# Weights stage: the output-gate half of the modulation computed as a two-row product, with its buffers, ring counts and spill

A Trainium2 kernel in raw Bass, reviewed for correctness before it was run.

## The reference

~~~python
import math
import jax
import jax.numpy as jnp
from jax import lax
import numpy as np
D_MODEL = 1024
BATCH = 1
SEQ = 1024
DEPTH = 2
GRID_W = 64
CTX_LEN = 256
NA_HEADS = 8
NA_HEAD_DIM = 64
NA_W = NA_HEADS * NA_HEAD_DIM
NA_KH = 8
NA_KW = 16
HY_W = 256
HY_ORDER = 2
HY_SHORT = 3
HY_BANDS = 8
HY_EMB = 1 + 2 * HY_BANDS
HY_FFN = 64
HY_FAST_DECAY = 0.3
HY_SLOW_DECAY = 1.5
HY_TARGET = 1e-2
RET_HEADS = 4
RET_HEAD_DIM = 64
RET_W = RET_HEADS * RET_HEAD_DIM
RET_CHUNK = 128
MIX_W = NA_W + HY_W + RET_W
IN_W = 4 * NA_W + 4 * HY_W + 4 * RET_W
ROPE_BASE = 10000.0
EPS = 1e-6
NEG_INF = -1e30
F32 = jnp.float32
kernel_name = 'hybrid_na_hyena_retention_dit_block'
def rms_norm(x, eps=EPS):
    xf = x.astype(F32)
    return (xf * lax.rsqrt(jnp.mean(xf * xf, axis=-1, keepdims=True) + eps)).astype(x.dtype)
def ada_modulation(cond, ada_w, ada_b):
    return jax.nn.silu(cond) @ ada_w + ada_b
def modulate(h, mod, norm_w):
    shift, scale, gate = jnp.split(mod, 3, axis=-1)
    return rms_norm(h) * norm_w * (1 + scale) + shift, gate
def split_projection(u):
    sizes = (3 * NA_W, NA_W, 3 * HY_W, HY_W, 3 * RET_W, RET_W)
    cuts = [int(s) for s in np.cumsum(sizes)[:-1]]
    return jnp.split(u, cuts, axis=-1)
def heads(u, n_heads, head_dim):
    return u.reshape(u.shape[0], u.shape[1], n_heads, head_dim)
def na_queries(u_na, q_gain):
    q = heads(u_na[..., :NA_W], NA_HEADS, NA_HEAD_DIM)
    return rms_norm(q) * q_gain * (NA_HEAD_DIM ** -0.5)
def na_keys_values(u_na, k_gain):
    k = heads(u_na[..., NA_W:2 * NA_W], NA_HEADS, NA_HEAD_DIM)
    v = heads(u_na[..., 2 * NA_W:], NA_HEADS, NA_HEAD_DIM)
    return rms_norm(k) * k_gain, v
def neighborhood_attention(q, k, v, k_ctx, v_ctx, rpb):
    B, L, H, Dh = q.shape
    rows = L // GRID_W
    kh = min(NA_KH, rows)
    r = jnp.arange(rows)
    row_idx = jnp.clip(r - kh // 2, 0, rows - kh)[:, None] + jnp.arange(kh)[None, :]
    cq = jnp.arange(GRID_W)
    ck = jnp.arange(GRID_W)
    col_start = jnp.clip(cq - NA_KW // 2, 0, GRID_W - NA_KW)
    col_ok = (ck[None, :] >= col_start[:, None]) & (ck[None, :] < col_start[:, None] + NA_KW)
    dr = row_idx - r[:, None] + (NA_KH - 1)
    dc = jnp.clip(ck[None, :] - cq[:, None] + (NA_KW - 1), 0, 2 * NA_KW - 2)
    bias = rpb[:, dr[:, None, :, None], dc[None, :, None, :]].astype(F32)
    qg = q.reshape(B, rows, GRID_W, H, Dh)
    kg = k.reshape(B, rows, GRID_W, H, Dh)[:, row_idx]
    vg = v.reshape(B, rows, GRID_W, H, Dh)[:, row_idx]
    s_loc = jnp.einsum('brqhd,brjkhd->bhrqjk', qg, kg).astype(F32) + bias[None]
    s_loc = jnp.where(col_ok[:, None, :], s_loc, NEG_INF)
    s_ctx = jnp.einsum('brqhd,bchd->bhrqc', qg, k_ctx).astype(F32)
    n_loc = kh * GRID_W
    s = jnp.concatenate([s_loc.reshape(B, H, rows, GRID_W, n_loc), s_ctx], axis=-1)
    p = jax.nn.softmax(s, axis=-1).astype(v.dtype)
    p_loc = p[..., :n_loc].reshape(B, H, rows, GRID_W, kh, GRID_W)
    p_ctx = p[..., n_loc:]
    o = jnp.einsum('bhrqjk,brjkhd->brqhd', p_loc, vg) + jnp.einsum('bhrqc,bchd->brqhd', p_ctx, v_ctx)
    return o.reshape(B, L, H * Dh)
def context_attention(q, k, v):
    B, Lc, H, Dh = q.shape
    s = jnp.einsum('bqhd,bkhd->bhqk', q, k).astype(F32)
    p = jax.nn.softmax(s, axis=-1).astype(v.dtype)
    return jnp.einsum('bhqk,bkhd->bqhd', p, v).reshape(B, Lc, H * Dh)
def hyena_filter_spectrum(L, w1, b1, w2, b2, w3, sin_freq):
    t = jnp.linspace(0.0, 1.0, L, dtype=F32)[:, None]
    omega = 2.0 * math.pi * jnp.arange(L, dtype=F32)[:, None] / L
    bands = jnp.linspace(1e-4, HY_BANDS - 1, HY_BANDS, dtype=F32)[None, :]
    z = jnp.concatenate([t, jnp.cos(bands * omega), -jnp.sin(bands * omega)], axis=-1)
    h = jnp.sin(sin_freq[0] * (z @ w1 + b1))
    h = jnp.sin(sin_freq[1] * (h @ w2 + b2))
    h = (h @ w3).astype(F32).reshape(L, HY_ORDER, 2, HY_W)
    deltas = jnp.abs(jnp.linspace(math.log(HY_TARGET) / HY_SLOW_DECAY,
                                  math.log(HY_TARGET) / HY_FAST_DECAY, HY_W, dtype=F32))
    h = h * jnp.exp(-t * deltas)[:, None, None, :]
    h_fwd = h[:, :, 0]
    h_bwd = h[1:, :, 1][::-1]
    filt = jnp.concatenate([h_fwd, jnp.zeros((1, HY_ORDER, HY_W), F32), h_bwd], axis=0)
    filt = filt / jnp.sum(jnp.abs(filt), axis=0, keepdims=True)
    return jnp.fft.rfft(filt, axis=0)
def fft_long_conv(u, filt_f, skip):
    L = u.shape[1]
    uf = u.astype(F32)
    y = jnp.fft.irfft(jnp.fft.rfft(uf, n=2 * L, axis=1) * filt_f[None], n=2 * L, axis=1)[:, :L]
    return (y + uf * skip).astype(u.dtype)
def short_conv(u, w, b):
    L = u.shape[1]
    pad = HY_SHORT // 2
    up = jnp.pad(u, ((0, 0), (pad, pad), (0, 0)))
    return sum(up[:, j:j + L] * w[j] for j in range(HY_SHORT)) + b
def hyena_mixer(u, conv_w, conv_b, filt_f, skip):
    z = short_conv(u, conv_w, conv_b)
    v, x1, x2 = jnp.split(z, 3, axis=-1)
    y = x1 * fft_long_conv(v, filt_f[:, 0], skip[0])
    return x2 * fft_long_conv(y, filt_f[:, 1], skip[1])
def retention_heads(u):
    q, k, v = [heads(a, RET_HEADS, RET_HEAD_DIM).astype(F32) for a in jnp.split(u, 3, axis=-1)]
    return q, k * (RET_HEAD_DIM ** -0.5), v
def axial_rope(x):
    L, D = x.shape[1], x.shape[-1]
    half = D // 2
    quarter = half // 2
    t = jnp.arange(L)
    pos = jnp.stack([t // GRID_W, t % GRID_W], axis=0).astype(F32)
    freqs = ROPE_BASE ** (-jnp.arange(quarter, dtype=F32) / quarter)
    ang = pos[:, :, None] * freqs
    outs = []
    for a in range(2):
        xa = x[..., a * half:(a + 1) * half]
        x1, x2 = xa[..., :quarter], xa[..., quarter:]
        cos = jnp.cos(ang[a])[None, :, None, :]
        sin = jnp.sin(ang[a])[None, :, None, :]
        outs += [x1 * cos - x2 * sin, x1 * sin + x2 * cos]
    return jnp.concatenate(outs, axis=-1).astype(x.dtype)
def retention_chunks(q, k, v, log_gamma, state0):
    B, L, H, Dk = q.shape
    Dv = v.shape[-1]
    n = L // RET_CHUNK
    qc = q.reshape(B, n, RET_CHUNK, H, Dk)
    kc = k.reshape(B, n, RET_CHUNK, H, Dk)
    vc = v.reshape(B, n, RET_CHUNK, H, Dv)
    pos = jnp.arange(RET_CHUNK, dtype=F32)
    diff = pos[:, None] - pos[None, :]
    decay_in = jnp.where(diff >= 0, jnp.exp(log_gamma[:, None, None] * jnp.maximum(diff, 0.0)), 0.0)
    scores = jnp.einsum('bnjhd,bnlhd->bnhjl', qc, kc) * decay_in
    o = jnp.einsum('bnhjl,bnlhe->bnjhe', scores, vc)
    zeta = jnp.exp(log_gamma[:, None] * (RET_CHUNK - 1 - pos))
    chunk_kv = jnp.einsum('bnlhd,hl,bnlhe->nbhde', kc, zeta, vc)
    chunk_decay = jnp.exp(log_gamma * RET_CHUNK)[None, :, None, None]
    def step(state, kv):
        return chunk_decay * state + kv, state
    _, prev = lax.scan(step, state0, chunk_kv)
    xi = jnp.exp(log_gamma[:, None] * (pos + 1.0))
    o = o + jnp.einsum('bnjhd,nbhde,hj->bnjhe', qc, prev, xi)
    return o.reshape(B, L, H, Dv)
def bidir_retention(q, k, v, log_gamma, state_fwd, state_bwd):
    flip = lambda a: a[:, ::-1]
    o_fwd = retention_chunks(q, k, v, log_gamma[0], state_fwd)
    o_bwd = retention_chunks(flip(q), flip(k), flip(v), log_gamma[1], state_bwd)
    return o_fwd + flip(o_bwd)
def context_final_states(k, v, log_gamma):
    Lc = k.shape[1]
    pos = jnp.arange(Lc, dtype=F32)
    w_fwd = jnp.exp(log_gamma[0][:, None] * (Lc - 1 - pos))
    w_bwd = jnp.exp(log_gamma[1][:, None] * pos)
    s_fwd = jnp.einsum('bmhd,hm,bmhe->bhde', k, w_fwd, v)
    s_bwd = jnp.einsum('bmhd,hm,bmhe->bhde', k, w_bwd, v)
    return s_fwd, s_bwd
def merge_branches(a, g_a, y, g_y, r, g_r, w_out):
    B, L, _ = a.shape
    r = rms_norm(r).reshape(B, L, RET_W).astype(a.dtype)
    z = jnp.concatenate([a * jax.nn.silu(g_a), y * jax.nn.silu(g_y), r * jax.nn.silu(g_r)], axis=-1)
    return z @ w_out
def hybrid_layer(x, ctx, mod_x, mod_c, norm_w, w_in, w_out, q_gain, k_gain, rpb,
                 conv_w, conv_b, hw1, hb1, hw2, hb2, hw3, sin_freq, skip, ret_log_rate,
                 with_ctx_out):
    B, L, _ = x.shape
    Lc = ctx.shape[1]
    hx, gate_x = modulate(x, mod_x[:, None, :], norm_w)
    hc, gate_c = modulate(ctx, mod_c, norm_w)
    na_x, ga_x, hy_x, gh_x, re_x, gr_x = split_projection(hx @ w_in)
    na_c, ga_c, hy_c, gh_c, re_c, gr_c = split_projection(hc @ w_in)
    log_gamma = -jnp.exp(ret_log_rate.astype(F32))
    k_c, v_c = na_keys_values(na_c, k_gain)
    k_x, v_x = na_keys_values(na_x, k_gain)
    a_x = neighborhood_attention(na_queries(na_x, q_gain), k_x, v_x, k_c, v_c, rpb)
    y_x = hyena_mixer(hy_x, conv_w, conv_b,
                      hyena_filter_spectrum(L, hw1, hb1, hw2, hb2, hw3, sin_freq), skip)
    rq_c, rk_c, rv_c = retention_heads(re_c)
    s_fwd, s_bwd = context_final_states(rk_c, rv_c, log_gamma)
    rq_x, rk_x, rv_x = retention_heads(re_x)
    r_x = bidir_retention(axial_rope(rq_x), axial_rope(rk_x), rv_x, log_gamma, s_fwd, s_bwd)
    x_new = x + gate_x * merge_branches(a_x, ga_x, y_x, gh_x, r_x, gr_x, w_out)
    if not with_ctx_out:
        return x_new, None
    a_c = context_attention(na_queries(na_c, q_gain), k_c, v_c)
    y_c = hyena_mixer(hy_c, conv_w, conv_b,
                      hyena_filter_spectrum(Lc, hw1, hb1, hw2, hb2, hw3, sin_freq), skip)
    zero_state = jnp.zeros((B, RET_HEADS, RET_HEAD_DIM, RET_HEAD_DIM), F32)
    r_c = bidir_retention(rq_c, rk_c, rv_c, log_gamma, zero_state, zero_state)
    ctx_new = ctx + gate_c * merge_branches(a_c, ga_c, y_c, gh_c, r_c, gr_c, w_out)
    return x_new, ctx_new
def setup_inputs(seed: int = 0) -> dict:
    key = jax.random.key(seed)
    ks = jax.random.split(key, 24)
    nrm = lambda k, shape, s: jax.random.normal(k, shape, F32) * s
    base_rate = jnp.log(-jnp.log1p(-(2.0 ** (-5.0 - jnp.arange(RET_HEADS, dtype=F32)))))
    return {
        'x': nrm(ks[0], (BATCH, SEQ, D_MODEL), 1.0),
        'c': nrm(ks[1], (BATCH, D_MODEL), 1.0),
        'ctx': nrm(ks[2], (BATCH, CTX_LEN, D_MODEL), 1.0),
        'c_ctx': nrm(ks[3], (D_MODEL,), 1.0),
        'norm_w': 1.0 + nrm(ks[4], (DEPTH, D_MODEL), 0.02),
        'ada_w': nrm(ks[5], (DEPTH, D_MODEL, 3 * D_MODEL), 0.5 * D_MODEL ** -0.5),
        'ada_b': nrm(ks[6], (DEPTH, 3 * D_MODEL), 0.02),
        'w_in': nrm(ks[7], (DEPTH, D_MODEL, IN_W), D_MODEL ** -0.5),
        'w_out': nrm(ks[8], (DEPTH, MIX_W, D_MODEL), MIX_W ** -0.5),
        'na_q_gain': 1.0 + nrm(ks[9], (DEPTH, NA_HEAD_DIM), 0.02),
        'na_k_gain': 1.0 + nrm(ks[10], (DEPTH, NA_HEAD_DIM), 0.02),
        'na_rpb': nrm(ks[11], (DEPTH, NA_HEADS, 2 * NA_KH - 1, 2 * NA_KW - 1), 0.05),
        'hy_conv_w': nrm(ks[12], (DEPTH, HY_SHORT, 3 * HY_W), HY_SHORT ** -0.5),
        'hy_conv_b': nrm(ks[13], (DEPTH, 3 * HY_W), 0.02),
        'hy_w1': nrm(ks[14], (DEPTH, HY_EMB, HY_FFN), HY_EMB ** -0.5),
        'hy_b1': nrm(ks[15], (DEPTH, HY_FFN), 0.02),
        'hy_w2': nrm(ks[16], (DEPTH, HY_FFN, HY_FFN), HY_FFN ** -0.5),
        'hy_b2': nrm(ks[17], (DEPTH, HY_FFN), 0.02),
        'hy_w3': nrm(ks[18], (DEPTH, HY_FFN, HY_ORDER * 2 * HY_W), HY_FFN ** -0.5),
        'hy_sin_freq': 1.0 + nrm(ks[19], (DEPTH, 2, HY_FFN), 0.05),
        'hy_skip': nrm(ks[20], (DEPTH, HY_ORDER, HY_W), 1.0),
        'ret_log_rate': base_rate[None, None, :] + nrm(ks[21], (DEPTH, 2, RET_HEADS), 0.05),
    }
def reference(x, c, ctx, c_ctx, norm_w, ada_w, ada_b, w_in, w_out, na_q_gain, na_k_gain, na_rpb,
              hy_conv_w, hy_conv_b, hy_w1, hy_b1, hy_w2, hy_b2, hy_w3, hy_sin_freq, hy_skip,
              ret_log_rate):
    for i in range(DEPTH):
        mod_x = ada_modulation(c, ada_w[i], ada_b[i])
        mod_c = ada_modulation(c_ctx, ada_w[i], ada_b[i])
        x, ctx = hybrid_layer(x, ctx, mod_x, mod_c, norm_w[i], w_in[i], w_out[i],
                              na_q_gain[i], na_k_gain[i], na_rpb[i],
                              hy_conv_w[i], hy_conv_b[i], hy_w1[i], hy_b1[i], hy_w2[i], hy_b2[i],
                              hy_w3[i], hy_sin_freq[i], hy_skip[i], ret_log_rate[i],
                              i < DEPTH - 1)
    return x
_drawn_inputs = setup_inputs
def setup_inputs(seed=0):
    import zlib
    import numpy as np
    out = dict(_drawn_inputs(seed))
    spreads = {}
    factors = {'norm_w': 7.619,
     'ada_b': 2.952,
     'na_q_gain': 39.924,
     'na_k_gain': 31.219,
     'na_rpb': 64.0,
     'hy_conv_b': 8.0,
     'hy_w1': 2.92,
     'hy_b1': 8.0,
     'hy_w2': 2.872,
     'hy_b2': 8.0,
     'hy_w3': 2.976,
     'hy_sin_freq': 8.0,
     'ret_log_rate': 8.0}
    for name, (base, spread) in spreads.items():
        noise = np.random.default_rng([zlib.crc32(name.encode()), seed]).standard_normal(out[name].shape)
        drawn = base * np.exp(spread * noise) if base else spread * noise
        out[name] = jnp.asarray(drawn.astype(out[name].dtype))
    for name, factor in factors.items():
        out[name] = (out[name] * factor).astype(out[name].dtype)
    return out
~~~

## The kernel before

This version passed the check below.

Parts that the change does not touch are left out, as marked.

~~~python
from contextlib import ExitStack
import math
import numpy as np
import concourse.bass as bass
from concourse import mybir
F32 = mybir.dt.float32
ALU = mybir.AluOpType
ACT = mybir.ActivationFunctionType
AX = mybir.AxisListType
P = 128
D = 1024
KC = D // P
L = 1024
LC = 256
DEPTH = 2
TC = LC // P
TILES = TC + L // P
TOK = LC + L
GRID = 64
NA_HEADS, HD = 8, 64
NA_W = NA_HEADS * HD
KH, KW = 8, 16
HW = 256
FFN = 64
EMB = 17
RH = 4
RW = RH * HD
EPS = 1e-6
NEG = -1e30
NF = 2 * L
T2 = 16
T1 = L // T2
NR = L // P
GROUPS = 16
HT = 8
WCH = 512
HY0 = 4 * NA_W
RE0 = HY0 + 4 * HW
MAGIC = 1.5 * 2.0 ** 23
TWO_PI_HI = 6.28125
TWO_PI_LO = 2.0 * math.pi - TWO_PI_HI
PI_F = 3.1415925
# ... lines 43 to 136 left out
class Ring:
    def __init__(self, name, banks, sem):
        self.banks, self.full, self.free = banks, sem(name + "_full"), sem(name + "_free")
        self.put, self.got = 0, 0
    def fill(self, pe):
        if self.put >= len(self.banks):
            pe.wait_ge(self.free, self.put - len(self.banks) + 1)
# ... lines 144 to 156 left out
class Build:
    def __init__(self, nc, a, out, ctx):
        self.nc, self.a, self.out, self.ctx = nc, a, out, ctx
        self.sems = []
        self.all_psum = ctx.enter_context(nc.psum_tensor("psum", [P, 8 * 512], F32))
        self.psum = [self.all_psum[:, i * 512:(i + 1) * 512] for i in range(8)]
    def sem(self, name):
        s = self.ctx.enter_context(self.nc.semaphore(name))
# ... lines 165 to 170 left out
def sbuf(ctx, nc, name, shape, side="left"):
    return ctx.enter_context(nc.sbuf_tensor(name, shape, F32, side=side))
def weight_chunk(k, n):
    def cols(w, c0, width=WCH, at=0):
        v = k.of_layer(w)[:, :, c0:c0 + width].rearrange("a (k p) n -> p (a k) n", p=P)
        return (slice(at, at + width), v)
    a = k.a
# ... lines 178 to 196 left out
class Split:
    def __init__(self, k, name, w_high, buffers):
        self.k, self.w_high, self.buffers = k, w_high, buffers
        self.s_wh, self.s_w, self.s_xh, self.s_x = (k.sem(name + n) for n in ("_w_high", "_w_split", "_x_high", "_x_split"))
        self.n = {s: 0 for s in ("wh", "wl", "w", "xh", "xl", "x")}
    def weights_high(self, act, n, chunks=range(KC)):
        w = wait_weights(self.k, act, n)
        for kc in chunks:
            act.activation(R32(self.w_high[:, kc, :]), w[:, kc, :], ACT.Copy).then_inc(self.s_wh, 1)
    def weights_low(self, dve, n, chunks=range(KC)):
        w = wait_weights(self.k, dve, n)
        for kc in chunks:
            self.n["wl"] += 1
            dve.wait_ge(self.s_wh, self.n["wl"])
            dve.tensor_tensor(R32(self.k.w_low[:, n % 2, kc, :]), w[:, kc, :], self.w_high[:, kc, :], ALU.subtract).then_inc(self.s_w, 1)
    def x_high(self, act, pieces):
        high, _ = self.buffers[self.n["xh"] % len(self.buffers)]
# ... lines 214 to 228 left out
    def product(self, pe, bank, x, w_low, first=False):
        high = self.w_high
        for kc in range(KC):
            if first:
                self.n["w"] += 1
                pe.wait_ge(self.s_w, self.n["w"])
            xh, xl = (part[:, kc, :] for part in x)
            pe.matmul(bank, R32(xh), R32(high[:, kc, :]), start=(kc == 0), stop=False)
            pe.matmul(bank, R32(xh), R32(w_low[:, kc, :]), start=False, stop=False)
            mm = pe.matmul(bank, R32(xl), R32(high[:, kc, :]), start=False, stop=(kc == KC - 1))
        return mm
def weights_stage(k):
    nc, a = k.nc, k.a
    with ExitStack() as mem:
        sb = lambda name, shape: sbuf(mem, nc, name, shape)
        time = sb("s1_time", [P, 2, P])
        fine = sb("s1_fine", [P, 2, GROUPS, 64])
        special = sb("s1_special", [P, 2, 64])
        cdft = sb("s1_cdft", [P, 2, 2, LC])
        cspecial = sb("s1_cspecial", [P, 2, 2, P])
        emb = sb("s1_emb", [EMB, TOK])
        decay = sb("s1_decay", [P, TILES, HW])
        w1, w2 = sb("s1_w1", [EMB, FFN]), sb("s1_w2", [FFN, FFN])
        w3 = sb("s1_w3", [FFN, 4 * HW])
        vec = sb("s1_vec", [FFN, 4])
        arg, turns, hid = sb("s1_arg", [FFN, TOK]), sb("s1_turns", [FFN, TOK]), sb("s1_hid", [FFN, TOK])
        taps = sb("s1_taps", [P, TILES, 2, HW])
        even, odd = sb("s1_even", [P, TILES, HW]), sb("s1_odd", [P, TILES, HW])
        mag = taps[:, :, 0, :]
        ones = sb("s1_ones", [P, P])
        part1, part2 = sb("s1_part1", [P, T2, HW]), sb("s1_part2", [P, GROUPS, HW])
        spec = sb("s1_spec", [P, 22, HW])
        cond = sb("s1_cond", [P, KC, 2])
        condb = sb("s1_condb", [P, 2, KC, P])
        gate_b, gate = sb("s1_gate_b", [P, D]), sb("s1_gate", [P, 2, D])
        ada_b = sb("s1_ada_b", [P, 2 * KC])
        normw = sb("s1_normw", [P, KC])
        s_tab, s_mod, s_w = k.sem("s1_tables_here"), k.sem("s1_mod_inputs_here"), k.sem("s1_mlp_weights_here")
        ra, rv = Ring("s1_act", k.psum[0:4], k.sem), Ring("s1_dve", k.psum[4:8], k.sem)
        s_arg, s_sin = k.sem("s1_arg"), k.sem("s1_sin")
        s_step, s_taps = k.sem("s1_dve_step"), k.sem("s1_magnitudes")
        s_both, s_even, s_odd = k.sem("s1_taps_ready"), k.sem("s1_even"), k.sem("s1_odd")
        s_shuf, k.s_spill = [k.sem(f"s1_shuffled{T}") for T in range(HT)], k.sem("s1_spilled")
        s_silu, s_condb = k.sem("s1_silu"), k.sem("s1_cond_spread")
        base = [0, 19, 36, 55, 72]
        SPILLS = (((0, 8), (16, 19), (21, 22)), ((8, 16), (19, 21)))
        ORDER_SPILLS = sum(map(len, SPILLS))
        k.spills = 2 * ORDER_SPILLS + 1
        used = [4, 8, 21, 22, 36, 38]
        with nc.Block() as block:
            @block.tensor
            def _(pe):
                def mlp(w, x):
                    for c0 in range(0, TOK, 512):
                        n = min(512, TOK - c0)
                        bank = rv.fill(pe)
                        pe.matmul(bank[0:FFN, 0:n], w[:, :], x[:, c0:c0 + n], start=True, stop=True).then_inc(rv.full, 1)
                def modulation(n):
                    w = wait_weights(k, pe, n)
                    if n < 4:
                        bank = rv.fill(pe)
                        for m in range(4):
                            for kc in range(KC):
                                mm = pe.matmul(bank[:, 2 * m:2 * m + 2], w[:, kc, m * P:(m + 1) * P], cond[:, kc, :],
                                               start=(kc == 0), stop=(kc == KC - 1))
                        mm.then_inc(rv.full, 1)
                    else:
                        pe.wait_ge(s_condb, 2)
                        for c in range(2):
                            bank = rv.fill(pe)
                            for kc in range(KC):
                                mm = pe.matmul(bank[:, :], condb[:, c, kc, :], w[:, kc, :], start=(kc == 0), stop=(kc == KC - 1))
                            mm.then_inc(rv.full, 1)
                    assert rv.put == used[n]
                pe.wait_ge(s_w, 7 * 16)
                mlp(w1, emb)
                pe.wait_ge(s_silu, 1)
                modulation(0)
                pe.wait_ge(s_sin, 1)
                mlp(w2, hid)
                modulation(1)
                pe.wait_ge(s_sin, 2)
                pe.wait_ge(s_tab, 6 * 16)
                for o in range(2):
                    for i in range(TILES):
                        bank = rv.fill(pe)
                        pe.matmul(bank[:, :], hid[:, i * P:(i + 1) * P], w3[:, o * 512:(o + 1) * 512],
                                  start=True, stop=True).then_inc(rv.full, 1)
                    for part, x in enumerate((even, odd)):
                        n = 2 * o + part
                        pe.wait_ge((s_even, s_odd)[part], o + 1)
                        assert ra.put == base[n]
                        for b in range(2):
                            for q in range(4):
                                bank = ra.fill(pe)
                                pe.matmul(bank[:, :], time[:, b, :], x[:, 2 * q:2 * q + 2, :],
                                          start=True, stop=True).then_inc(ra.full, 1)
                        if part == 0:
                            pe.wait_ge(s_taps, o + 1)
                            for tiles in (range(0, 8), range(8, 10)):
                                bank = rv.fill(pe)
                                for i in tiles:
                                    mm = pe.matmul(bank[:, 0:HW], ones[:, :], mag[:, i, :], start=(i == tiles[0]), stop=(i == tiles[-1]))
                                mm.then_inc(rv.full, 1)
                        bank = ra.fill(pe)
                        for T in range(2):
                            for kk in range(2):
# ... lines 336 to 338 left out
                        if part == 0:
                            bank = ra.fill(pe)
                            for kk in range(2):
                                mm = pe.matmul(bank[:, 0:HW], cspecial[:, 0, kk, :], x[:, 8 + kk, :], start=(kk == 0), stop=(kk == 1))
                            mm.then_inc(ra.full, 1)
                        modulation(n + 2)
                        for T in range(HT):
                            pe.wait_ge(s_shuf[T], 32 * (n + 1))
                            bank = ra.fill(pe)
                            for h in range(2):
                                g = 2 * T + h
                                lhs = special[:, 1, :] if part and g == 0 else fine[:, part, g, :]
                                mm = pe.matmul(bank[64 * h:64 * h + 64, 0:HW], lhs, part2[:, g, :], start=True, stop=True)
                            mm.then_inc(ra.full, 1)
                        if part == 0:
                            bank = ra.fill(pe)
                            pe.matmul(bank[0:64, 0:HW], special[:, 0, :], part2[:, 0, :], start=True, stop=True)
                            pe.matmul(bank[64:128, 0:HW], fine[:, 0, 1, :], part2[:, 1, :], start=True, stop=True).then_inc(ra.full, 1)
            @block.sync
            def _(sp):
                this = k.of_layer
                sp.dma_start(w1[:, :], this(a["hy_w1"]).rearrange("a k n -> (a k) n")).then_inc(s_w, 16)
                sp.dma_start(emb[:, :], a["emb"]).then_inc(s_w, 16)
                sp.dma_start(w2[:, :], this(a["hy_w2"]).rearrange("a k n -> (a k) n")).then_inc(s_w, 16)
                sp.dma_start(vec[:, 0:1], this(a["hy_b1"]).rearrange("a n -> n a")).then_inc(s_w, 16)
                sp.dma_start(vec[:, 1:2], this(a["hy_b2"]).rearrange("a n -> n a")).then_inc(s_w, 16)
                sp.dma_start(vec[:, 2:4], this(a["hy_sin_freq"]).rearrange("a f n -> n (a f)")).then_inc(s_w, 16)
                sp.dma_start(w3[:, :], this(a["hy_w3"]).rearrange("a k n -> (a k) n")).then_inc(s_w, 16)
                sp.dma_start(cond[:, :, 0], a["c_ctx"].rearrange("(k p) -> p k", p=P)).then_inc(s_mod, 16)
                sp.dma_start(cond[:, :, 1], a["c"].rearrange("a (k p) -> p (a k)", p=P)).then_inc(s_mod, 16)
                sp.dma_start(ada_b[:, :], this(a["ada_b"])[:, 0:2 * D].rearrange("a (k p) -> p (a k)", p=P)).then_inc(s_mod, 16)
                sp.dma_start(normw[:, :], this(a["norm_w"]).rearrange("a (k p) -> p (a k)", p=P)).then_inc(s_mod, 16)
                sp.dma_start(gate_b[:, :], this(a["ada_b"])[:, 2 * D:3 * D].to_broadcast((P, D))).then_inc(s_mod, 16)
                load_weights(k, sp, 0)
                sp.dma_start(decay[:, :, :], a["decay"]).then_inc(s_tab, 16)
                sp.dma_start(time[:, :, :], a["dft_time"]).then_inc(s_tab, 16)
                sp.dma_start(fine[:, :, :, :], a["dft_fine"]).then_inc(s_tab, 16)
                sp.dma_start(special[:, :, :], a["fine_special"]).then_inc(s_tab, 16)
                sp.dma_start(cdft[:, :, :, :], a["cdft"]).then_inc(s_tab, 16)
                sp.dma_start(cspecial[:, :, :, :], a["cdft_special"]).then_inc(s_tab, 16)
                load_weights(k, sp, 1)
                with sp.If(k.layer < 1):
                    sp.dma_start(k.out[0], a["x"][0]).then_inc(k.s_start, 16)
                    sp.dma_start(k.context, a["ctx"][0]).then_inc(k.s_start, 16)
                for m in (2, 3):
                    sp.wait_ge(rv.full, used[m - 2])
                    load_weights(k, sp, m)
                for n in range(4):
                    sp.wait_ge(ra.free, base[n] + 8)
                    if n >= 1:
                        sp.wait_ge(ra.full, base[n])
                    for g in range(GROUPS):
                        sp.dma_start(part2[:, g, :], part1[8 * g:8 * g + 8, :, :]).then_inc(s_shuf[g // 2], 16)
                    sp.wait_ge(rv.full, used[n + 2])
                    load_weights(k, sp, n + 4)
                    sp.wait_ge(ra.free, base[n + 1])
                    for first, end in SPILLS[n % 2]:
                        sp.dma_start(k.spectra[n // 2, :, first:end, :], spec[:, first:end, :]).then_inc(k.s_spill, 16)
                sp.wait_ge(rv.free, used[5])
                sp.dma_start(k.gates, gate[0:1, :, :]).then_inc(k.s_spill, 16)
            @block.gpsimd
            def _(pool):
                for o in range(2):
                    pool.wait_ge(s_both, o + 1)
                    pool.tensor_tensor(odd[:, :, :], taps[:, :, 0, :], taps[:, :, 1, :], ALU.subtract).then_inc(s_odd, 1)
            @block.scalar
            def _(act):
                act.wait_ge(s_mod, 5 * 16)
                act.activation(cond[:, :, :], cond[:, :, :], ACT.Silu).then_inc(s_silu, 1)
                for n in range(2):
                    act.wait_ge(s_arg, n + 1)
                    if n == 1:
                        act.wait_ge(rv.full, 7)
                    act.activation(hid[:, :], arg[:, :], ACT.Sin).then_inc(s_sin, 1)
                for n in range(4):
                    part = n % 2
                    if n >= 1:
                        for T in range(HT):
                            act.wait_ge(s_shuf[T], 32 * n)
                    for b in range(2):
                        for q in range(4):
# ... lines 420 to 422 left out
                    if n == 2:
                        act.wait_ge(k.s_spill, 16 * ORDER_SPILLS)
                    first = (17, 19)[part]
                    act.activation(spec[:, first:first + 2, :], ra.read(act)[:, :].rearrange("p (a c) -> p a c", a=2), ACT.Copy).then_inc(ra.free, 1)
# ... lines 427 to 433 left out
            def _(dve):
                step = Chain(s_step, dve)
                def sin_argument(n):
                    for c0 in range(0, TOK, 512):
                        w = min(512, TOK - c0)
                        bank = rv.read(dve)
                        dve.tensor_scalar(arg[:, c0:c0 + w], bank[0:FFN, 0:w], vec[:, n:n + 1], vec[:, 2 + n:3 + n],
                                          ALU.add, ALU.mult).then_inc(rv.free, 1)
                    dve.wait_ge(rv.free, rv.got)
                    step(dve.tensor_scalar(turns[:, :], arg[:, :], 1.0 / (2 * math.pi), MAGIC, ALU.mult, ALU.add))
                    step(dve.tensor_scalar(turns[:, :], turns[:, :], MAGIC, None, ALU.subtract))
                    step(dve.scalar_tensor_tensor(out=arg[:, :], in0=turns[:, :], scalar=-TWO_PI_HI, in1=arg[:, :], op0=ALU.mult, op1=ALU.add))
                    step(dve.scalar_tensor_tensor(out=arg[:, :], in0=turns[:, :], scalar=-TWO_PI_LO, in1=arg[:, :], op0=ALU.mult, op1=ALU.add))
                    dve.tensor_scalar(arg[:, :], arg[:, :], PI_F, -PI_F, ALU.min, ALU.max).then_inc(s_arg, 1)
                def modulation(n):
                    if n < 4:
                        dst = (k.shift if n < 2 else k.scale)[:, 4 * (n % 2):4 * (n % 2) + 4, :]
                        both = lambda x, c0: x[:, c0:c0 + 4].unsqueeze(2).to_broadcast((P, 4, 2))
                        bank = rv.read(dve)
                        dve.tensor_tensor(dst, bank[:, 0:8].rearrange("p (m c) -> p m c", c=2), both(ada_b, 4 * n), ALU.add).then_inc(rv.free, 1)
                        if n >= 2:
                            dve.wait_ge(rv.free, rv.got)
                            step(dve.scalar_tensor_tensor(out=dst, in0=dst, scalar=1.0, in1=both(normw, 4 * (n - 2)), op0=ALU.add, op1=ALU.mult))
                    else:
                        c0 = (n - 4) * 512
                        for c in range(2):
                            bank = rv.read(dve)
                            dve.tensor_tensor(gate[:, c, c0:c0 + 512], bank[:, :], gate_b[:, c0:c0 + 512], ALU.add).then_inc(rv.free, 1)
                dve.memset(ones[:, :], 1.0).then_inc(s_step, 1)
                step.n += 1
                dve.wait_ge(s_w, 7 * 16)
                dve.wait_ge(s_mod, 5 * 16)
                sin_argument(0)
                dve.wait_ge(s_silu, 1)
                for c in range(2):
                    dve.tensor_copy(condb[:, c, :, :], cond[:, :, c].unsqueeze(2).to_broadcast((P, KC, P))).then_inc(s_condb, 1)
                modulation(0)
                dve.wait_ge(s_sin, 1)
                sin_argument(1)
                modulation(1)
                dve.wait_ge(s_tab, 6 * 16)
                for o in range(2):
                    for i in range(TILES):
                        bank = rv.read(dve)
                        dve.tensor_tensor(taps[:, i, :, :], bank[:, :].rearrange("p (w c) -> p w c", w=2),
                                          decay[:, i, :].unsqueeze(1).to_broadcast((P, 2, HW)), ALU.mult).then_inc(rv.free, 1)
                    dve.wait_ge(rv.free, rv.got)
                    step(dve.memset(taps[0:1, 0, 1, :], 0.0))
                    if o == 1:
                        dve.wait_ge(ra.full, base[2])
                    dve.memset(taps[0:1, 8, 1, :], 0.0).then_inc(s_both, 1)
                    dve.wait_ge(s_both, o + 1)
                    fwd, bwd = taps[:, :, 0, :], taps[:, :, 1, :]
                    dve.tensor_tensor(even[:, :, :], fwd, bwd, ALU.add).then_inc(s_even, 1)
                    dve.wait_ge(s_even, o + 1)
                    dve.wait_ge(s_odd, o + 1)
                    for x in (fwd, bwd):
                        step(dve.scalar_tensor_tensor(out=x, in0=x, scalar=-1.0, in1=x, op0=ALU.mult, op1=ALU.max))
                    dve.tensor_tensor(mag, fwd, bwd, ALU.add).then_inc(s_taps, 1)
                    for which in range(2):
                        bank = rv.read(dve)
# ... lines 495 to 499 left out
def norm_stage(k):
    nc = k.nc
    BUFS = 3
    with ExitStack() as mem:
# ... lines 504 to 513 left out
        with nc.Block() as block:
            @block.sync
            def _(sp):
                sp.wait_ge(k.s_start, 2 * 16)
                for i in range(TILES):
                    if i >= BUFS:
                        sp.wait_ge(ra.full, i - BUFS + 1)
                    sp.dma_start(x[:, i % BUFS, :], stream_tile(k, i)).then_inc(s_x[i % BUFS], 16)
                sp.wait_ge(k.s_spill, 16 * k.spills)
            @block.scalar
            def _(act):
# ... lines 525 to 543 left out
            def _(dve):
                dve.memset(eps[:, :], EPS).then_inc(s_eps, 1)
                step = Chain(s_step, dve)
                def transposed(i):
                    bank = rv.read(dve)
                    c = int(i >= TC)
                    per = lambda v: v[:, 0:4, c].unsqueeze(2).to_broadcast((P, 4, P))
                    four = lambda v: v.rearrange("p (m t) -> p m t", m=4)
                    dve.tensor_tensor(four(tmp[:, i % 2, :]), four(bank[:, :]), per(k.scale), ALU.mult).then_inc(rv.free, 1)
                    dve.wait_ge(rv.free, rv.got)
                    dve.tensor_tensor(k.hxT[:, 0:4, i * P:(i + 1) * P], four(tmp[:, i % 2, :]), per(k.shift), ALU.add).then_inc(s_step, 1)
                for i in range(TILES):
                    dve.wait_ge(s_rms, i + 1)
# ... lines 557 to 563 left out
            def _(pe):
                for i in range(TILES):
                    pe.wait_ge(s_scaled, i + 1)
                    for half, ring in enumerate((rv, ra)):
                        bank = ring.fill(pe)
                        for m in range(4):
                            c0 = (4 * half + m) * P
                            ins = pe.transpose(bank[:, m * P:(m + 1) * P], x[:, i % BUFS, c0:c0 + P], k.ident[:, :])
                        ins.then_inc(ring.full, 1)
def hyena_stage(k):
    nc, a_in = k.nc, k.a
    with ExitStack() as mem:
# ... lines 576 to 587 left out
        with nc.sbuf_tensor("s3_w_high", [P, KC, WCH], F32) as w_high, nc.sbuf_tensor("s3_x_parts", [P, 2, KC, P], F32) as x_parts:
# ... lines 589 to 598 left out
        PROJECTIONS = [(n, i) for n in (6, 7) for i in range(NR + TC)]
# ... lines 600 to 602 left out
        A = [20, 36]
        with nc.Block() as block:
            @block.tensor
            def _(pe):
                for n, i in PROJECTIONS:
                    bank, x = ra.fill(pe), split.tile(pe)
# ... lines 609 to 651 left out
            def _(sp):
                this = k.of_layer
                sp.dma_start(convw, this(a_in["hy_conv_w"]).rearrange("a j c -> a (j c)").to_broadcast((P, 9 * HW))).then_inc(s_conv, 16)
                sp.dma_start(convb, this(a_in["hy_conv_b"]).to_broadcast((P, 3 * HW))).then_inc(s_conv, 16)
                sp.dma_start(k.skip[:, :, :], this(a_in["hy_skip"]).rearrange("a o c -> a (o c)").to_broadcast((P, 2 * HW))).then_inc(s_conv, 16)
                sp.dma_start(time[:, :, :], a_in["dft_time"]).then_inc(s_tab, 16)
                sp.dma_start(itime[:, :, :], a_in["idft_time"]).then_inc(s_tab, 16)
# ... lines 659 to 666 left out
                sp.wait_ge(ra.free, 20)
                sp.dma_start(k.context_columns, uc[:, :, :]).then_inc(s_spill, 16)
                sp.wait_ge(s_ready, 1)
                for o in range(2):
# ... lines 671 to 685 left out
                sp.wait_ge(s_back, 32 * GROUPS)
                sp.wait_ge(s_spill, 16)
            @block.scalar
            def _(act):
# ... lines 690 to 736 left out
            def _(dve):
# ... lines 738 to 756 left out
                for o in range(2):
# ... lines 758 to 760 left out
                    for T in range(HT):
# ... lines 762 to 767 left out
                        step.n += 1
                        dve.tensor_tensor(t, x, aux[:, 8 + T, :].unsqueeze(1).to_broadcast((P, 2, HW)), ALU.mult).then_inc(rv.free, 1)
                        dve.wait_ge(rv.free, rv.got)
                        dve.tensor_tensor(y[:, 0, :], y[:, 0, :], t[:, 1, :], ALU.subtract)
                        dve.tensor_tensor(y[:, 1, :], y[:, 1, :], t[:, 0, :], ALU.add).then_inc(s_prod, 1)
                    dve.wait_ge(s_prod, HT * (o + 1))
                    dve.wait_ge(s_skip, o + 1)
                    for q in range(4):
# ... lines 776 to 778 left out
                        dve.tensor_tensor(t, bank[:, :].rearrange("p (a c) -> p a c", a=2),
                                          k.inv_sum[:, o, 0, :].unsqueeze(1).to_broadcast((P, 2, HW)), ALU.mult).then_inc(rv.free, 1)
                        dve.wait_ge(rv.free, rv.got)
                        step(dve.tensor_tensor(x, x, t, ALU.add))
# ... lines 783 to 789 left out
ROWS = L // GRID
# ... lines 791 to 797 left out
def attention_stage(k):
    nc, a_in = k.nc, k.a
    PAIRS = NA_HEADS // 2
    UNITS = 2 * TILES
    NW = (KH + 1) * GRID
    BLOCKS = TC + (NW + P - 1) // P
    with ExitStack() as mem:
# ... lines 805 to 817 left out
        with nc.sbuf_tensor("s4_x_parts", [P, 2, 2, KC, P], F32) as x_parts:
# ... lines 819 to 830 left out
        RU = 2 * TILES
        ZU = (TILES + 3) // 4
# ... lines 833 to 853 left out
        with nc.Block() as block:
            @block.sync
            def _(sp):
                this = k.of_layer
                for c, name in enumerate(("na_q_gain", "na_k_gain")):
                    for h in range(2):
                        sp.dma_start(gains[64 * h:64 * h + 64, c:c + 1], this(a_in[name]).rearrange("a n -> n a")).then_inc(s_in, 16)
                sp.dma_start(mask[:, :], a_in["colmask"]).then_inc(s_in, 16)
                for h in range(NA_HEADS):
# ... lines 863 to 875 left out
            def _(pool):
                pool.wait_ge(s_in, 5 * 16)
                for h in range(NA_HEADS):
# ... lines 879 to 882 left out
                    if h >= 2:
                        pool.wait_ge(s_max, UNITS * (h // 2) - 1 + h % 2)
                    pool.tensor_tensor(t, raw[:, :, ::-1], mask[:, :].unsqueeze(1).to_broadcast((P, 2 * KH, GRID)), ALU.add).then_inc(s_pool, 1)
                    pool.wait_ge(s_pool, 3 * h + 1)
                    pool.tensor_copy(inner[:, h % 2], t[:, 3:4 + KH, :]).then_inc(s_pool, 1)
# ... lines 888 to 892 left out
            def _(pe):
# ... lines 894 to 900 left out
                def projections(pair):
# ... lines 902 to 908 left out
                    for i in range(TILES):
                        bank, x = ring.fill(pe), split.tile(pe)
# ... lines 911 to 972 left out
            def _(act):
# ... lines 974 to 1003 left out
                for pair in range(PAIRS):
# ... lines 1005 to 1027 left out
                    act.wait_ge(s_vg, TILES * (pair + 1))
                    act.activation(g, g, ACT.Silu).then_inc(s_silu, 1)
                    n0, n1 = pair * UNITS, (pair + 1) * UNITS
                    for n in range(n0, n1 + 2, 2):
# ... lines 1032 to 1040 left out
            def _(dve):
# ... lines 1042 to 1088 left out
                def gated(n):
# ... lines 1090 to 1093 left out
                    else:
                        step(dve.tensor_tensor(slot[:, 2:3], slot[:, 0:1], slot[:, 1:2], ALU.add))
                        step(dve.reciprocal(slot[:, 3:4], slot[:, 2:3]))
                    dve.wait_ge(s_silu, pair + 1)
                    dve.wait_ge(s_o, n + 1)
                    z = g[:, i, h * HD:(h + 1) * HD]
                    dve.scalar_tensor_tensor(out=z, in0=k.psum[6 + n % 2][:, 0:HD], scalar=slot[:, 3:4], in1=z, op0=ALU.mult, op1=ALU.mult).then_inc(s_z, 1)
                for pair in range(PAIRS):
# ... lines 1102 to 1110 left out
                    for i in range(TILES):
                        n = TILES * pair + i
                        dve.wait_ge(s_sq, n + 1)
                        dve.tensor_reduce(norm[:, i % 2, 0, :], square[:, :].rearrange("p (h d) -> p h d", d=HD), AX.X, ALU.add).then_inc(s_ss, 1)
                        dve.wait_ge(s_rt, n + 1)
                        step(dve.reciprocal(norm[:, i % 2, 2, :], norm[:, i % 2, 1, :]))
# ... lines 1117 to 1121 left out
                        dve.tensor_tensor(qk[:, i % 2, :].rearrange("p (h w d) -> p h w d", w=2, d=HD), twice(bank[:, 0:256].rearrange("p (h d) -> p h d", d=HD)),
                                          twice(norm[:, i % 2, 2, :].unsqueeze(2).to_broadcast((P, 4, HD))), ALU.mult).then_inc(ring.free, 1)
                        if i + 2 < TILES:
                            split.x_low(dve, columns(i + 2))
# ... lines 1126 to 1140 left out
CHAINS = (list(range(TILES)), [1, 0] + list(range(TILES - 1, TC - 1, -1)))
def retention_stage(k):
    nc, a_in = k.nc, k.a
    with ExitStack() as mem:
# ... lines 1145 to 1153 left out
        with nc.sbuf_tensor("s5_w_high", [P, KC, WCH], F32) as w_high, nc.sbuf_tensor("s5_x_parts", [P, 2, 2, KC, P], F32) as x_parts:
# ... lines 1155 to 1169 left out
        with nc.Block() as block:
            @block.sync
            def _(sp):
                rates = k.of_layer(a_in["ret_log_rate"])
                sp.dma_start(rate[:, :], rates.rearrange("a d h -> a (d h)").to_broadcast((P, 8))).then_inc(s_tab, 16)
                for h2 in range(2):
                    src = rates.rearrange("a d (p h) -> a (d p) h", h=2)[:, :, h2]
                    sp.dma_start(rate_p[64 * h2:64 * h2 + 64, :], src.to_broadcast((64, 4))).then_inc(s_tab, 16)
                sp.dma_start(rest[:, :], a_in["rest"].rearrange("p d h -> p (d h)")).then_inc(s_tab, 16)
                sp.dma_start(dist[:, :, :], a_in["dist"]).then_inc(s_tab, 16)
# ... lines 1180 to 1186 left out
            def _(pe):
                for ring, n in ((rv, 12), (ra, 13)):
                    for i in range(TILES):
                        bank, x = ring.fill(pe), split.tile(pe)
# ... lines 1191 to 1311 left out
            def _(pool):
# ... lines 1313 to 1318 left out
                for j in range(TILES - 1):
                    if j >= 2:
                        pool.wait_ge(rv.full, TILES + j - 1)
                    for d in range(2):
# ... lines 1323 to 1325 left out
                        pool.tensor_tensor(kz[:, j % 2, d, :].rearrange("p (h e) -> p h e", h=RH),
                                           qk[:, t, RW:2 * RW].rearrange("p (h e) -> p h e", h=RH),
                                           zeta[:, RH * d:RH * d + RH].unsqueeze(2).to_broadcast((P, RH, HD)), ALU.mult).then_inc(s_kz, 1)
            @block.vector
            def _(dve):
# ... lines 1331 to 1340 left out
                for h in range(RH):
# ... lines 1342 to 1344 left out
                    step(dve.tensor_tensor(tmp[:, P:2 * P], tmp[:, P:2 * P], dist[:, 3, :], ALU.mult))
                    dve.tensor_tensor(dst, dst, tmp[:, P:2 * P], ALU.add).then_inc(s_table, 1)
                dve.wait_ge(s_table, 1 + RH)
                dve.tensor_scalar(zeta[:, :], zeta[:, :], HD ** -0.5, None, ALU.mult).then_inc(s_table, 1)
                for i in range(TILES):
# ... lines 1350 to 1364 left out
                    dve.wait_ge(rv.free, rv.got)
                    dve.tensor_tensor(o2, o2, t2, ALU.add).then_inc(s_rope, 1)
                for t in range(TILES + 2, 2 * TILES):
                    split.x_low(dve, columns(t))
# ... lines 1369 to 1401 left out
                for i in range(TILES):
# ... lines 1403 to 1406 left out
                    dve.wait_ge(s_sq, i + 1)
                    dve.tensor_reduce(stat[:, i % 2, 0, :], square[:, i % 2, :].rearrange("p (h e) -> p h e", h=RH), AX.X, ALU.add).then_inc(s_ss, 1)
                normed(TILES - 1)
def output_stage(k):
    nc, a_in = k.nc, k.a
    BUFS = 3
    ORDER = list(range(TC, TILES)) + list(range(TC))
    IMAGE = TILES - TC
    CONTEXT_UNITS = 7
    with ExitStack() as mem:
# ... lines 1417 to 1438 left out
        with nc.Block() as block:
            @block.sync
            def _(sp):
# ... lines 1442 to 1451 left out
                for n in range(BUFS):
                    load(n)
                sp.dma_start(gate[:, :, :], k.gates.to_broadcast((P, 2, D))).then_inc(s_gate, 16)
                with not_last(sp):
                    sp.dma_start(u[:, :, :], uc).then_inc(s_tab, 16)
# ... lines 1457 to 1460 left out
                    sp.dma_start(after[P - 1:P, 0, :], uc[0:1, 1, 0:3 * HW]).then_inc(s_tab, 16)
                    sp.dma_start(convw[:, :, :], this(a_in["hy_conv_w"]).rearrange("a j c -> a (j c)").to_broadcast((P, 9 * HW))).then_inc(s_tab, 16)
                    sp.dma_start(convb[:, :], this(a_in["hy_conv_b"]).to_broadcast((P, 3 * HW))).then_inc(s_tab, 16)
                    sp.dma_start(cdft[:, :, :, :], a_in["cdft"]).then_inc(s_tab, 16)
                    sp.dma_start(cidft[:, :, :, :], a_in["cidft"]).then_inc(s_tab, 16)
# ... lines 1466 to 1485 left out
            def _(pe):
                def tile(n):
                    x = split[0].tile(pe)
                    for h in range(2):
                        split[h].product(pe, ring.fill(pe)[:, :], x, k.w_low[:, h], first=(n == 0)).then_inc(ring.full, 1)
                def forward(o):
                    pe.wait_ge(s_v, o + 1)
# ... lines 1493 to 1542 left out
            def _(dve):
# ... lines 1544 to 1546 left out
                def tile(n):
                    i = ORDER[n]
                    dve.wait_ge(s_x[n % BUFS], 16 * (n // BUFS + 1))
                    for h in range(2):
                        c = slice(h * WCH, (h + 1) * WCH)
                        bank = ring.read(dve)
                        dve.tensor_tensor(y[:, h, :], bank[:, :], gate[:, int(i >= TC), c], ALU.mult).then_inc(ring.free, 1)
                        dve.wait_ge(ring.free, ring.got)
                        ins = dve.tensor_tensor(x[:, n % BUFS, c], x[:, n % BUFS, c], y[:, h, :], ALU.add)
# ... lines 1556 to 1615 left out
INPUTS = ("x", "c", "ctx", "c_ctx", "norm_w", "ada_w", "ada_b", "w_in", "w_out", "na_q_gain", "na_k_gain", "na_rpb",
          "hy_conv_w", "hy_conv_b", "hy_w1", "hy_b1", "hy_w2", "hy_b2", "hy_w3", "hy_sin_freq", "hy_skip", "ret_log_rate")
def program(nc, a, out, scratch, depth=DEPTH):
    with ExitStack() as ctx:
# ... lines 1620 to 1624 left out
        with nc.sbuf_tensor("weights_low", [P, 2, KC, WCH], F32) as k.w_low:
# ... lines 1626 to 1630 left out
        s_ident, k.s_start = (ctx.enter_context(nc.semaphore(n)) for n in ("identity_here", "streams_copied"))
# ... lines 1632 to 1637 left out
        with nc.Fori(0, depth) as layer:
            k.layer = layer
            with ExitStack() as held:
                sb = lambda name, shape: sbuf(held, nc, name, shape, side="right")
                weights_stage(k)
                with nc.sbuf_tensor("hxT", [P, KC, TOK], F32) as k.hxT:
                    norm_stage(k)
                    with nc.sbuf_tensor("hyena_x_parts", [P, 2, KC, P], F32, side="right") as k.x_parts:
# ... lines 1646 to 1659 left out
def build(nc, arrays):
    a = {n: nc.dram_tensor("in_" + n, v.shape, F32, kind="ExternalInput").ap() for n, v in arrays.items()}
    out = nc.dram_tensor("out", (1, L, D), F32, kind="ExternalOutput").ap()
    spectra = nc.dram_tensor("filter_spectra", (2, P, 22, HW), F32, kind="Internal").ap()
    context = nc.dram_tensor("context_stream", (LC, D), F32, kind="Internal").ap()
    columns = nc.dram_tensor("context_hyena_columns", (P, TC, 4 * HW), F32, kind="Internal").ap()
    gates = nc.dram_tensor("gates", (1, 2, D), F32, kind="Internal").ap()
# ... lines 1667 to 1682 left out
~~~

## The change

The gate part of the modulation is needed only as one row per stream (context and image), yet it was computed on all 128 partitions from a spread copy of the conditioning vector. The change uses the two columns of `cond` directly as the stationary operand, so one accumulation per weight chunk yields both rows at PSUM partitions 0 and 1. The spread copy `condb`, its semaphore, half of the gate matmuls and 12 KiB per partition of buffers go away. The ring counts in `used` and the store to `k.gates` are adapted to the smaller form.

~~~diff
--- before.py
+++ after.py
@@ -258,24 +258,23 @@
         ones = sb("s1_ones", [P, P])
         part1, part2 = sb("s1_part1", [P, T2, HW]), sb("s1_part2", [P, GROUPS, HW])
         spec = sb("s1_spec", [P, 22, HW])
         cond = sb("s1_cond", [P, KC, 2])
-        condb = sb("s1_condb", [P, 2, KC, P])
-        gate_b, gate = sb("s1_gate_b", [P, D]), sb("s1_gate", [P, 2, D])
+        gate_b, gate = sb("s1_gate_b", [2, D]), sb("s1_gate", [2, D])
         ada_b = sb("s1_ada_b", [P, 2 * KC])
         normw = sb("s1_normw", [P, KC])
         s_tab, s_mod, s_w = k.sem("s1_tables_here"), k.sem("s1_mod_inputs_here"), k.sem("s1_mlp_weights_here")
         ra, rv = Ring("s1_act", k.psum[0:4], k.sem), Ring("s1_dve", k.psum[4:8], k.sem)
         s_arg, s_sin = k.sem("s1_arg"), k.sem("s1_sin")
         s_step, s_taps = k.sem("s1_dve_step"), k.sem("s1_magnitudes")
         s_both, s_even, s_odd = k.sem("s1_taps_ready"), k.sem("s1_even"), k.sem("s1_odd")
         s_shuf, k.s_spill = [k.sem(f"s1_shuffled{T}") for T in range(HT)], k.sem("s1_spilled")
-        s_silu, s_condb = k.sem("s1_silu"), k.sem("s1_cond_spread")
+        s_silu = k.sem("s1_silu")
         base = [0, 19, 36, 55, 72]
         SPILLS = (((0, 8), (16, 19), (21, 22)), ((8, 16), (19, 21)))
         ORDER_SPILLS = sum(map(len, SPILLS))
         k.spills = 2 * ORDER_SPILLS + 1
-        used = [4, 8, 21, 22, 36, 38]
+        used = [4, 8, 21, 22, 35, 36]
         with nc.Block() as block:
             @block.tensor
             def _(pe):
                 def mlp(w, x):
@@ -292,14 +291,12 @@
                                 mm = pe.matmul(bank[:, 2 * m:2 * m + 2], w[:, kc, m * P:(m + 1) * P], cond[:, kc, :],
                                                start=(kc == 0), stop=(kc == KC - 1))
                         mm.then_inc(rv.full, 1)
                     else:
-                        pe.wait_ge(s_condb, 2)
-                        for c in range(2):
-                            bank = rv.fill(pe)
-                            for kc in range(KC):
-                                mm = pe.matmul(bank[:, :], condb[:, c, kc, :], w[:, kc, :], start=(kc == 0), stop=(kc == KC - 1))
-                            mm.then_inc(rv.full, 1)
+                        bank = rv.fill(pe)
+                        for kc in range(KC):
+                            mm = pe.matmul(bank[0:2, :], cond[:, kc, :], w[:, kc, :], start=(kc == 0), stop=(kc == KC - 1))
+                        mm.then_inc(rv.full, 1)
                     assert rv.put == used[n]
                 pe.wait_ge(s_w, 7 * 16)
                 mlp(w1, emb)
                 pe.wait_ge(s_silu, 1)
@@ -367,9 +364,9 @@
                 sp.dma_start(cond[:, :, 0], a["c_ctx"].rearrange("(k p) -> p k", p=P)).then_inc(s_mod, 16)
                 sp.dma_start(cond[:, :, 1], a["c"].rearrange("a (k p) -> p (a k)", p=P)).then_inc(s_mod, 16)
                 sp.dma_start(ada_b[:, :], this(a["ada_b"])[:, 0:2 * D].rearrange("a (k p) -> p (a k)", p=P)).then_inc(s_mod, 16)
                 sp.dma_start(normw[:, :], this(a["norm_w"]).rearrange("a (k p) -> p (a k)", p=P)).then_inc(s_mod, 16)
-                sp.dma_start(gate_b[:, :], this(a["ada_b"])[:, 2 * D:3 * D].to_broadcast((P, D))).then_inc(s_mod, 16)
+                sp.dma_start(gate_b[:, :], this(a["ada_b"])[:, 2 * D:3 * D].to_broadcast((2, D))).then_inc(s_mod, 16)
                 load_weights(k, sp, 0)
                 sp.dma_start(decay[:, :, :], a["decay"]).then_inc(s_tab, 16)
                 sp.dma_start(time[:, :, :], a["dft_time"]).then_inc(s_tab, 16)
                 sp.dma_start(fine[:, :, :, :], a["dft_fine"]).then_inc(s_tab, 16)
@@ -394,9 +391,9 @@
                     sp.wait_ge(ra.free, base[n + 1])
                     for first, end in SPILLS[n % 2]:
                         sp.dma_start(k.spectra[n // 2, :, first:end, :], spec[:, first:end, :]).then_inc(k.s_spill, 16)
                 sp.wait_ge(rv.free, used[5])
-                sp.dma_start(k.gates, gate[0:1, :, :]).then_inc(k.s_spill, 16)
+                sp.dma_start(k.gates[0], gate[:, :]).then_inc(k.s_spill, 16)
             @block.gpsimd
             def _(pool):
                 for o in range(2):
                     pool.wait_ge(s_both, o + 1)
@@ -455,19 +452,15 @@
                             dve.wait_ge(rv.free, rv.got)
                             step(dve.scalar_tensor_tensor(out=dst, in0=dst, scalar=1.0, in1=both(normw, 4 * (n - 2)), op0=ALU.add, op1=ALU.mult))
                     else:
                         c0 = (n - 4) * 512
-                        for c in range(2):
-                            bank = rv.read(dve)
-                            dve.tensor_tensor(gate[:, c, c0:c0 + 512], bank[:, :], gate_b[:, c0:c0 + 512], ALU.add).then_inc(rv.free, 1)
+                        bank = rv.read(dve)
+                        dve.tensor_tensor(gate[:, c0:c0 + 512], bank[0:2, :], gate_b[:, c0:c0 + 512], ALU.add).then_inc(rv.free, 1)
                 dve.memset(ones[:, :], 1.0).then_inc(s_step, 1)
                 step.n += 1
                 dve.wait_ge(s_w, 7 * 16)
                 dve.wait_ge(s_mod, 5 * 16)
                 sin_argument(0)
-                dve.wait_ge(s_silu, 1)
-                for c in range(2):
-                    dve.tensor_copy(condb[:, c, :, :], cond[:, :, c].unsqueeze(2).to_broadcast((P, KC, P))).then_inc(s_condb, 1)
                 modulation(0)
                 dve.wait_ge(s_sin, 1)
                 sin_argument(1)
                 modulation(1)
~~~

## The check

The check is the build for the chip, then a run in the instruction-level simulator with its race detector on. The run must end, and the outputs must be finite and agree with the reference within bounds. The ways it can end:

A. it passes
B. a data race: two accesses to the same memory (SBUF, PSUM or DRAM) that nothing orders, a PSUM bank conflict among them
C. a semaphore race: a wait that different increments can meet, or an increment or clear that is not ordered with a wait and can change what the wait sees
D. deadlock or hang: instructions wait on each other for ever, whether the build finds the cycle, the simulator stops, or the run times out
E. NaN or inf turns up in an output or on the way
F. wrong values: finite, but they differ from the reference by more than the check allows
G. a read of memory that was never written or still holds another tile's data, or an access out of bounds
H. the build refuses the kernel: no space, an operand or instruction that the hardware rules do not allow, or a check of the builder such as low-precision accumulation
I. the chip stops the program with an error

## The review, before the run

**Ring counts (highest risk).** `used` gates both the weight reloads and the final store, so it must equal the real fills.
- `mlp(w1)` fills 3 banks (1280 columns in 512s), and modulation 0 makes 4.
- `mlp(w2)` makes 7, and modulation 1 makes 8.
- In order 0, ten tap tiles make 18, two magnitude sums make 20, and modulations 2 and 3 make 21 and 22.
- In order 1, ten tiles make 32, two sums make 34, and modulations 4 and 5 now take one bank each, making 35 and 36.

The new list `[4, 8, 21, 22, 35, 36]` matches, and `assert rv.put == used[n]` checks it on the PE side. DVE now reads one bank per gate chunk and increments `rv.free` once, so `rv.free` ends at 36. `sp.wait_ge(rv.free, used[5])` is therefore reached, and only after both gate halves are written. A leftover 38 would have hung.

**Weight buffers.** `sp.wait_ge(rv.full, used[n + 2])` before `load_weights(k, sp, n + 4)` waits for 35 before chunk 6 replaces chunk 4. It waits for 36 before chunk 7 replaces chunk 5. Each count is posted by the last matmul that reads the old chunk.

**Removed waits.** `s_condb` ordered only the spread copy with PE. PE now reads `cond` itself, and `pe.wait_ge(s_silu, 1)` before `modulation(0)` already orders every later `cond` read behind the in-place Silu. DVE no longer reads `cond`, so its dropped `s_silu` wait protected nothing else. `ada_b`, `normw` and `gate_b` remain behind `dve.wait_ge(s_mod, 5 * 16)`, and there are still five loads on that semaphore. The spread copies did not count on `s_step`, so `Chain` is undisturbed.

**Matmul form.** The stationary operand `cond[:, kc, :]` is [128, 2] with unit step, and the moving operand is [128, 512] fp32. The output `bank[0:2, :]` is 2 × 512 fp32, which is exactly one bank. `start` on kc 0 clears the bank over the first quadrant. The Trainium skill's PSUM page says that other partitions of a written quadrant get their bits set with stale data. Only rows 0 and 1 are read, and the later users of these banks that are shown open with `start=True` or are transposes. No second group is open in the bank. The two-column stationary operand is unusual, but no stated rule forbids it, and `mlp` already writes a partial partition range.

**Layout.** Row c comes from `cond[:, :, c]`, with context at 0 and image at 1. `k.gates` is (1, 2, D), so `k.gates[0]` is (2, D) and matches `gate[:, :]`. The output stage still broadcasts `k.gates` and selects `int(i >= TC)`, the same order. The bias broadcast to (2, D) gives both rows the same `ada_b` slice. The two add instructions cover columns 0–511 and 512–1023, so all of `gate` is written before the store.

**Spills in flight past the block.** The gate store is awaited only at the end of `norm_stage`, by `sp.wait_ge(k.s_spill, 16 * k.spills)`. The count stays 2·5 + 1 = 11 DMAs. Meanwhile `hxT` and the norm buffers reuse the left side.
- `spec` precedes `cond` and keeps its place, about 122 to 145 KiB above the stage's base.
- `gate` moves down from about 157 to about 149 KiB.
- `hxT` is 40 KiB, and the norm buffers visible (three 4 KiB rows, `tmp`) add about 16 KiB, so they stay far below.

SBUF use only shrinks.

**Numerics.** The fp32 products and the kc order are those of before.

**Least trust.** The moved `gate` buffer, whose store crosses the stage boundary; the addresses above close it, subject to the omitted norm allocations being small. The two-column stationary operand comes next.

Chances: A 94, B 1.5, C 0.5, D 1, E 0.3, F 1, G 0.5, H 1, I 0.2.

Forecast: A.

## The result

The version passed the check.

## Which parts matter

Each of these was run through the same check:

- the change without its part at lines 371 to 371 (from `sp.dma_start(gate_b[:, :], this(a["ada_b"])[:, 2 * D:3 * D].to_broadca`) of the kernel before: was refused by the build ("AssertionError: in_.size() = 131072, out.size() = 2048 in_.shape = (128, 1024), out.shape = (2, 1024) /   line 1672, in kernel: program(nc, a, out, scratch) /   line 1635, in program: weights_stage(k)")
- the change without its part at lines 398 to 398 (from `sp.dma_start(k.gates, gate[0:1, :, :]).then_inc(k.s_spill, 16)`) of the kernel before: was refused by the build ("IndexError: too many indices for AP: access pattern is 2-dimensional, but 3 were indexed /   line 1672, in kernel: program(nc, a, out, scratch) /   line 1635, in program: weights_stage(k)")

## Why

The gate product now fills one bank per weight chunk instead of two, so the counts of `rv` fills from the first gate chunk on had to move together; the earlier ones stay.

**Counts.** The fills are:
- 3 for `mlp(w1)` and 1 for modulation 0, making 4.
- 3 for `mlp(w2)` and 1 for modulation 1, making 8.
- 10 tap tiles and 2 magnitude sums, making 20, then modulations 2 and 3, making 21 and 22.
- 10 tiles and 2 sums, making 34, then the two gate chunks, making 35 and 36.

This is `used = [4, 8, 21, 22, 35, 36]`. DVE makes one read and one `rv.free` increment per gate chunk, so `sp.wait_ge(rv.free, used[5])` is met exactly when both halves of `gate` are written. With the old tail 36, 38, `assert rv.put == used[n]` would stop the build at modulation 4, where `rv.put` is 35 (not run).

**Weight reload.** `sp.wait_ge(rv.full, used[n + 2])` sits before `load_weights(k, sp, n + 4)`. For n = 2 and n = 3 it waits for 35 and 36, each posted by the last gate matmul that reads the chunk. Moving `mm.then_inc(rv.full, 1)` into the kc loop would post too early and break the counts (not run).

**`cond` read directly.** Silu writes `cond` in place. PE passes `pe.wait_ge(s_silu, 1)` before modulation 0, so all its later reads of `cond` follow Silu. The removed `s_condb` ordered only the spread copy, and the removed DVE wait on `s_silu` served only the DVE reads for that copy.

**PSUM.** Each gate product opens with `start=(kc == 0)` on `bank[0:2, :]`, which is 512 fp32 columns, one bank. By the Trainium skill's PSUM page, a matmul write also sets the written bits on the unused partitions of its quadrant. Nothing reads rows 2 to 31 of that product, and the later groups shown in this stage open with `start`.

**Layout and shapes.** Row 0 comes from `c_ctx` and row 1 from `c`. The output stage selects `gate[:, int(i >= TC), c]`, the same order. Swapping the rows would give finite wrong values (not run).

The runs with a part left out decide the two DMA shapes. With the 128-row source for `gate_b`, the build stops at `in_.size() = 131072, out.size() = 2048`. With `gate[0:1, :, :]`, it stops at `IndexError: too many indices for AP`. Both lines are therefore necessary, and both slips are loud.

**Store in flight.** The gate store is still one DMA, so `k.spills` stays 2·5 + 1 = 11, and `sp.wait_ge(k.s_spill, 16 * k.spills)` in the norm stage asks for all of it. The allocations shown put `gate` about 149 KiB above the stage's base, while `hxT` takes 40 KiB.

**Not settled.** The runs do not separate the effects of the new `used` values, the removed waits and the matmul form; only the whole passed. The norm stage's own allocations are left out above, so the address argument for the store in flight is partial, though the passing run with the race detector agrees with it.

## On a chip

The PSUM page says that the chip gives no error when written bits are mishandled, only wrong numbers; here `start` on the first matmul and the fact that only two rows are read keep the gate rows clear of that by the code. Nothing shown reports an fp32 matmul with a two-column stationary operand on a chip, nor the rounding of these products there.

## The review in hindsight

The forecast was right. The deciding step was counting the fills of `rv` through both orders to 35 and 36, then tying those values to the weight reloads and the gate store. It also closed the removed waits by finding `pe.wait_ge(s_silu, 1)` ahead of every PE read of `cond`.

One sentence is wrong: "A leftover 38 would have hung." The review had just quoted `assert rv.put == used[n]`. That assert runs while the program is traced, and with 38 left in place it would meet `rv.put` equal to 36 and stop the build. The slip would belong to letter H, not D.

The two DMA shapes were checked correctly, and the runs with a part left out confirm that each edit was needed.

## What to carry to other kernels

When a change alters how many banks a ring hands out, recount every fill from the start and compare it with each wait, reload and store keyed to that count. When a buffer loses partitions or a dimension, follow every DMA that names it: here two such DMAs left unchanged were each refused by the build. When a copy and its semaphore are removed, find the line that still orders the original data before its new readers.
